# A change to a kernel

A Trainium2 kernel in raw Bass. Each change is traced through the code before it is run; then its result is given, and at the end why.

## The inputs

From the reference program:

~~~python
D_MODEL = 1024
BATCH = 1
SEQ = 1024
DEPTH = 1
HEAD_DIM = 64
N_Q_HEADS = 16
N_KV_HEADS = 4
Q_PER_KV = N_Q_HEADS // N_KV_HEADS
ATTN_WIDTH = N_Q_HEADS * HEAD_DIM
KV_WIDTH = N_KV_HEADS * HEAD_DIM
DILATED_PATTERNS = ((128, 1), (512, 4), (2048, 16))
ATTN_BLOCK = 128
ROPE_THETA = 10000.0
SSM_HEADS = 16
SSM_HEAD_DIM = 64
SSM_WIDTH = SSM_HEADS * SSM_HEAD_DIM
SSM_STATE = 128
SSM_GROUPS = 2
SSM_HEADS_PER_GROUP = SSM_HEADS // SSM_GROUPS
BC_WIDTH = SSM_GROUPS * SSM_STATE
CONV_WIDTH = 4
CONV_CHANNELS = SSM_WIDTH + 2 * BC_WIDTH
SSD_CHUNK = 128
DT_MIN = 0.001
DT_MAX = 0.1
A_INIT_MIN = 1.0
A_INIT_MAX = 16.0
MIX_WIDTH = ATTN_WIDTH + SSM_WIDTH
IN_SPLITS = (
    ATTN_WIDTH,
    ATTN_WIDTH + KV_WIDTH,
    ATTN_WIDTH + 2 * KV_WIDTH,
    ATTN_WIDTH + 2 * KV_WIDTH + CONV_CHANNELS,
    ATTN_WIDTH + 2 * KV_WIDTH + CONV_CHANNELS + SSM_WIDTH,
)
IN_PROJ_COLS = IN_SPLITS[-1] + SSM_HEADS
D_FF = 2816
MACARON_WEIGHT = 0.5
NORM_EPS = 1e-6
~~~

The reference program's inputs, by name, type and shape:

~~~text
x: float32 [1, 1024, 1024]
positions: int32 [1, 1024]
ffn1_pre_norm: float32 [1, 1024]
ffn1_w_gate: float32 [1, 1024, 2816]
ffn1_w_up: float32 [1, 1024, 2816]
ffn1_w_down: float32 [1, 2816, 1024]
ffn1_post_norm: float32 [1, 1024]
mix_pre_norm: float32 [1, 1024]
w_in: float32 [1, 1024, 4112]
conv_w: float32 [1, 4, 1536]
conv_b: float32 [1, 1536]
dt_bias: float32 [1, 16]
a_log: float32 [1, 16]
d_skip: float32 [1, 16]
ssm_norm: float32 [1, 1024]
w_out: float32 [1, 2048, 1024]
mix_post_norm: float32 [1, 1024]
ffn2_pre_norm: float32 [1, 1024]
ffn2_w_gate: float32 [1, 1024, 2816]
ffn2_w_up: float32 [1, 1024, 2816]
ffn2_w_down: float32 [1, 2816, 1024]
ffn2_post_norm: float32 [1, 1024]
~~~

## The kernel

This version passes the check below. Parts that the changes do not touch are left out, as marked.

~~~python
from contextlib import ExitStack
import numpy as np
import concourse.bass as bass
from concourse import mybir
F32 = mybir.dt.float32
FR = mybir.dt.float32r
I32 = mybir.dt.int32
ALU = mybir.AluOpType
ACT = mybir.ActivationFunctionType
P = 128
S = 1024
D = 1024
KT = D // P
# ... lines 14 to 19 left out
HD = 64
HEADS = 16
KVH = 4
CH = S // P
XBC_T = 12
Z_T = 8
X0 = 4
EARLY_Z = 4
MIX_T = 16
ATT_T = 8
GROUPS = 2
# ... lines 31 to 33 left out
CONVW, CONVB, SSMN, DSK, INVF, EPSC = 48, 96, 108, 116, 124, 125
NCOLS = 126
# ... lines 36 to 48 left out
def build(nc, a):
    with ExitStack() as ctx:
        sems = {}
        def sem(name):
            if name[:3] in ("f1_", "f2_"):
                name = "ff_" + name[3:]
            if name not in sems:
                sems[name] = ctx.enter_context(nc.semaphore(name))
            return sems[name]
        map_base = -(-nc.sbuf_base // 64) * 64
        def at(name, kb, shape, dt=F32):
            return nc.alloc_sbuf_tensor_at(name, shape, dt, offset=map_base + int(kb * KB))
        def wait(eng, name, value):
            if not isinstance(value, int) or value > 0:
                eng.wait_ge(sem(name), value + (FFN_COUNTS[name[3:]] if name[:3] == "f2_" else 0))
# ... lines 64 to 66 left out
        acth = at("act_hi", 96, [P, 2, S], FR)
        actl = at("act_lo", 104, [P, 2, S], FR)
# ... lines 69 to 71 left out
        raww = at("raw_tile", 152, [P, KT, P])
# ... lines 73 to 114 left out
        cols = at("cols", 206, [P, NCOLS])
# ... lines 116 to 134 left out
        vall = at("v_all", 142, [P, CH, 256])
        dtr = at("dt_raw", 151, [P, CH, HEADS])
# ... lines 137 to 145 left out
        vwh = at("v_weights_hi", 96, [P, KT, 272], FR)
        vwl = at("v_weights_lo", 104.5, [P, KT, 272], FR)
        xbc = at("xbc", 96, [P, XBC_T, S])
        yt = at("y_features", 112, [P, 8, S])
        cv = at("conv_in", 206.75, [P, 2, S + 4])
# ... lines 151 to 156 stand in the diff
        xw = at("x_to_end", 88, [P, HEADS, HD])
        st = at("state", 92, [P, HEADS, HD])
        xt = at("x_tokens", 172, [P, HEADS, HD])
        ya = at("y_tokens", 176, [P, HEADS, HD])
        yo = at("y_off", 180, [P, HEADS, HD])
        rows = at("cum_rows", 184, [P, HEADS, P])
        hp = at("state_decayed", 206.75, [P, HEADS, HD])
        bt = at("b_tokens", 210.75, [P, GROUPS, P])
        cbm = at("cb_causal", 211.75, [P, GROUPS, P])
        small = {n: at(n, 144 + 0.5 * i, [P, CH, HEADS]) for i, n in enumerate(
            ["dt_x", "dt_abs", "dt_e", "dt_u", "dt_ln", "dt_c", "dt", "adt", "acs", "eac", "tmp", "wend", "chd", "cst"])}
# ... lines 168 to 173 stand in the diff
        psum = ctx.enter_context(nc.psum_tensor("psum", [P, 8, 512], F32))
        def banks(b, n=1):
            return psum[:, b:b + n, :].rearrange("p b n -> p (b n)")
# ... lines 177 to 179 left out
        mixed = nc.dram_tensor("attention_scratch", (ATT_T, P, S), F32).ap()
# ... lines 181 to 190 left out
        class Plan:
            def __init__(self):
                self.steps, self.lines = {}, {}
            def add(self, engine, line, step, cost, *after):
                self.steps[step] = (engine, cost, [x for x in after if x])
                self.lines.setdefault((engine, line), []).append(step)
            def order(self, rank):
                done, free, end, order = dict.fromkeys(self.lines, 0), {}, {}, {}
# ... lines 199 to 230 left out
        def rstd_act_rows(act, t, bank=4):
            act.wait_ge(sem("rstd_row_mm"), RSTD[t])
            act.copy(rb[:], banks(bank, 2)).then_inc(sem("rstd_rb"), 1)
# ... lines 234 to 236 left out
        def rstd_dve(v, t):
# ... lines 238 to 240 left out
            v.tensor_tensor(diag[:], ident[:].unsqueeze(1).to_broadcast([P, CH, P]),
                            rc[:].unsqueeze(2).to_broadcast([P, CH, P]), ALU.mult).then_inc(sem("rstd_diag"), 1)
# ... lines 243 to 248 left out
        def post_act(act, t, done, base):
            for h in range(NH2):
                for d in range(KT):
                    n = past(t, "a_sq") + h * KT + d
                    wait(act, done, base + h * KT + d + 1)
# ... lines 254 to 257 left out
        def turn_sp(sp, t, src, dst, after=lambda k: None):
# ... lines 259 to 269 left out
        def turn_dve(v, t, post, pre, after=lambda k: None):
# ... lines 271 to 304 left out
        def turn_act(act, t, post, pre, after=lambda k: None, first=lambda: None):
# ... lines 306 to 335 left out
        def ffn_sp(sp, p, wgu, wd, src):
# ... lines 337 to 369 left out
            sp.dma_start(raww[:], wd[FT - 2]).then_inc(sem(p + "_d_in0"), 16)
        def product_pe(pe, o, w_hi, w_lo, a_hi, a_lo, more=False):
# ... lines 372 to 489 left out
        def down_pe(pe, p, i, h, slots=(wh, wl, acth, actl)):
            w_h, w_l, a_h, a_l = slots
            for d in range(KT):
                u = 16 * i + 8 * h + d
                wait(pe, p + "_acc", u - 3)
                o, x = banks(4 + d % 4), slice(h * HALF, (h + 1) * HALF)
                for s in range(2):
                    pe.matmul(o, w_h[:, s, d, :], a_h[:, s, x], start=(s == 0), stop=False)
                    pe.matmul(o, w_h[:, s, d, :], a_l[:, s, x], start=False, stop=False)
                    mm = pe.matmul(o, w_l[:, s, d, :], a_h[:, s, x], start=False, stop=(s == 1))
                mm.then_inc(sem(p + "_down_mm"), 1)
        def down_dve(v, p, i, first, last=False, t=None, between=lambda h, d: None):
# ... lines 502 to 526 left out
        def gu_hi(act, p, n):
# ... lines 528 to 530 left out
            act.copy(guh[:, n % 2], gul_raw[:, n % 2]).then_inc(sem(p + "_gu_hi"), 1)
# ... lines 532 to 535 left out
        def d_hi(act, p, i, s):
# ... lines 537 to 539 left out
            act.copy(wh[:, s], down_raw(i, s)).then_inc(sem(p + "_d_hi"), 1)
# ... lines 541 to 547 left out
        def ffn_act(act, p, t, pre):
# ... lines 549 to 553 left out
            def plain(u):
# ... lines 555 to 559 left out
                act.copy(acth[:, s, half(h)], tu[:]).then_inc(sem(p + "_act_hi"), 1)
# ... lines 561 to 576 left out
            act.copy(s1_hi[:], s1_raw[:]).then_inc(sem(p + "_s_act"), 1)
            wait(act, p + "_s_dve", 8)
            act.copy(s2_hi[:], s2_raw[:]).then_inc(sem(p + "_s_act"), 1)
# ... lines 580 to 582 left out
            for k in range(KH):
                act.activation(nh[:, k, half(0)], d3[:, k, :], ACT.Copy, scale=gain(k)).then_inc(sem(p + "_s_act"), 1)
# ... lines 585 to 587 left out
            for n in range(2):
                act.copy(s4_hi[n][:], s4_raw[:, 2 * n:2 * n + 2, :]).then_inc(sem(p + "_s_act"), 1)
            def v_hi(i, s, n):
                wait(act, f"{p}_v{n + 1}_in", at_tile(i, s, 16, 16))
                act.copy(b_hi[:, n], v_raw[:, n]).then_inc(sem(p + "_t_hi"), 1)
            def sum_hi(i, s, n, to, of):
                wait(act, p + "_t_raw", at_tile(i, s, 4, n))
                act.copy(to, of).then_inc(sem(p + "_t_hi"), 1)
            def g2_hi(i, s):
                wait(act, p + "_g_in", at_tile(i, s, 16, 16))
                wait(act, p + "_seven", at_tile(i, s, 7, 0))
                act.copy(b_hi[:, 2], g_raw[:, 1]).then_inc(sem(p + "_t_hi"), 1)
# ... lines 600 to 607 left out
            def tile(i, s, more):
# ... lines 609 to 611 left out
                def act_hi(x, h):
                    wait(act, p + "_read", at_tile(i, s, 11, 11 if h else 8))
                    wait(act, p + "_down_mm", 16 * i - 8 + 8 * h)
                    act.copy(acth[:, s, half(h)], x[:]).then_inc(sem(p + "_act_hi"), 1)
                wait(act, p + "_seven", at_tile(i, s, 7, 1))
                wait(act, p + "_act_lo", 4 * i + 2 * s - 1)
                act.copy(e1[:], banks(0)).then_inc(sem(p + "_s_out"), 1)
# ... lines 619 to 657 left out
            for k in range(KH):
                act.activation(nh[:, k, half(0)], s1_raw[:, k, :], ACT.Copy, scale=gain(k)).then_inc(sem(p + "_s_act"), 1)
# ... lines 660 to 664 left out
        def ffn_dve(v, p, t, pre):
            def gain(k):
                return cols[:, pre + k:pre + k + 1]
            def plain(u, fill=lambda n: None):
# ... lines 669 to 682 left out
                v.tensor_tensor(actl[:, s, x], tu[:], acth[:, s, x].bitcast(F32), ALU.subtract).then_inc(sem(p + "_act_lo"), 1)
# ... lines 684 to 958 left out
        def half_rms_act(act, e, h, bank):
            act.wait_ge(sem("rstd_sum_cols"), RSTD[e])
            act.activation(rc0[:, 4 * h:4 * h + 4], psum[:, bank, 4 * h:4 * h + 4], ACT.Sqrt, bias=cols[:, EPSC:EPSC + 1],
                           scale=1.0 / D).then_inc(sem("rstd_rms"), 1)
# ... lines 963 to 972 left out
        def half_rb_act(act, e, h, bank):
            act.wait_ge(sem("rstd_row_mm"), RSTD[e])
            act.copy(rb[:, half(h)], banks(bank)).then_inc(sem("rstd_rb"), 1)
# ... lines 976 to 978 left out
        def tail_pe(pe, p, t, step, e):
# ... lines 980 to 996 left out
            elif step in ("down_first", "down_hi", "down_lo", "down"):
# ... lines 998 to 1012 left out
                if step in ("down_lo", "down"):
                    wait(pe, p + "_act_lo", 4 * i + 2 * h + 2)
                    pe.matmul(o, wh[:, 1, d, :], actl[:, 1, x], start=False, stop=True).then_inc(sem(p + "_down_mm"), 1)
# ... lines 1016 to 1036 left out
        def tail_dve(v, p, t, step, e, post, pre=None):
# ... lines 1038 to 1104 left out
        def tail_act(act, p, t, step, e, pre=None):
# ... lines 1106 to 1111 left out
            elif step == "act_hi":
# ... lines 1113 to 1115 left out
                act.copy(acth[:, e[0] % 2, half(h)], tu[:]).then_inc(sem(p + "_act_hi"), 1)
# ... lines 1117 to 1169 left out
        def rope_tables_act(act):
            act.wait_ge(sem("rope_step"), 8)
            act.activation(cosq[:], ang[:], ACT.Sin, scale=0.5).then_inc(sem("rope_sin"), 1)
# ... lines 1173 to 1186 left out
        def w_hi(act, q, n, slot, used):
            act.wait_ge(sem(q + "_w_in"), 16 * n)
            wait(act, q + "_mm", used)
            act.copy(wh[:, slot], raww[:]).then_inc(sem(q + "_w_hi"), 1)
        def w_lo(v, q, n, slot):
            v.wait_ge(sem(q + "_w_hi"), n + 1 if q == "at" else n)
            v.tensor_tensor(wl[:, slot], raww[:], wh[:, slot].bitcast(F32), ALU.subtract).then_inc(sem(q + "_w_lo"), 1)
# ... lines 1194 to 1201 left out
        NEXT_TILES = TILES[3:]
        THROUGH = [1 + max(n for n, (f, _) in enumerate(TILES) if f == g) for g in range(KVH)]
        FILL = ([("q", *e) for e in NEXT_TILES] + [("z", t) for t in range(EARLY_Z)] + [("x", t) for t in range(XBC_T)]
# ... lines 1205 to 1207 left out
        def xz_count(f, h):
            return 2 * (f - len(NEXT_TILES)) + h + 1
# ... lines 1210 to 1220 left out
        def first_group_steps(add):
# ... lines 1222 to 1234 left out
            for h in range(NH2):
# ... lines 1236 to 1241 left out
                for t in range(3):
                    done = ("first", h, KT - 1) if h or t < 2 else ("first_k", KT - 1)
# ... lines 1244 to 1249 left out
                for c in range(4 * h, 4 * h + 4):
                    add("PE", "v", ("v", c), 3.0, ("v_w_lo",), ("lo", "t1", h, KT - 1), ("acc", 1, 5),
                        ("v_read", c - 2) if c > 1 else None)
                    add("DVE", "v", ("v_read", c), 0.5, ("v", c), ("rc", f"t1_pre{h}"))
        def ssd_steps(add):
            add("DVE", "prep", ("prep", 0), 0.7, ("v_lo", KVH - 1), ("exp", *SCORES[-1]))
            add("ACT", "prep", ("prep_e", 0), 1.6, ("prep", 0))
            add("DVE", "prep", ("prep", 1), 0.9, ("prep_e", 0))
            add("ACT", "prep", ("prep_e", 1), 0.6, ("prep", 1))
            add("DVE", "prep", ("prep", 2), 0.7, ("prep_e", 1))
            add("PE", "prep", ("cum",), 1.0, ("prep", 2), ("low", *BLOCKS[-1]))
            add("DVE", "prep", ("prep", 3), 0.7, ("cum",))
            add("SP", "prep", ("cum_out",), 5.0, ("prep", 3))
            add("ACT", "prep", ("prep_e", 2), 0.9, ("prep", 3))
            add("DVE", "prep", ("prep", 4), 0.2, ("prep_e", 2))
            for c in range(CH):
                def was(step, n=1):
# ... lines 1267 to 1292 stand in the diff
        def mixer_plan():
            plan = Plan()
            add = plan.add
            tail_steps(add, "t1")
            first_group_steps(add)
# ... lines 1298 to 1304 stand in the diff
                w = f + 3
                if f:
                    weights(w, last[f - 2] if f > 1 else ("first", 1, KT - 1))
                for h in range(NH2):
# ... lines 1309 to 1313 left out
                    for q in range(PARTS):
                        add("PE", "fill", ("part", f, h, q), 0.68, ("w_lo", w) if q + h == 0 else None,
                            free if q == 0 else None)
                    last[f] = ("part", f, h, PARTS - 1)
                    taken[f, h] = ("evict", f, h)
                    if kind == "q":
                        add("DVE", "pieces", ("evict", f, h), 0.69, last[f], row[h])
                        add("POOL", "cos", ("cos", f, h), 1.33, ("evict", f, h), ("qk_lo", e[0] - 1, 5))
                    elif kind == "z":
                        add("DVE", "pieces", ("evict", f, h), 0.69, last[f], ("z_out", e[0] - 2) if e[0] > 1 else None)
                    else:
                        add("DVE", "pieces", ("evict", f, h), 0.69, last[f], ("conv", e[0] - 2, 3) if e[0] > 1 else None,
                            ("score", 2, CH - 1, 3))
                if kind == "q":
                    for h in range(NH2):
                        add("PE", "fill", ("rot", f, h), 0.78, taken[f, 1], ("evict", f, h), taken[f, 0])
                        add("DVE", "pieces", ("sin", f, h), 1.4, ("rot", f, h), ("cos", f, h))
                        taken[f, 1] = row[h] = ("sin", f, h)
                elif kind == "z":
                    add("SP", "z", ("z_out", e[0]), 5.0, ("evict", f, 1))
                else:
                    for j in range(4):
                        add("DVE", "conv", ("conv", e[0], j), 1.27, ("conv", e[0], j - 1) if j else ("evict", f, 1),
                            ("x_silu", e[0] - 3) if j == 0 and e[0] > 2 else None, ("qk_lo", KVH - 1, 5))
                    add("ACT", "x_silu", ("x_silu", e[0]), 1.05, ("conv", e[0], 3), ("att_out", KVH - 1))
# ... lines 1339 to 1347 stand in the diff
            for g in range(KVH):
                add("ACT", "v", ("v_hi", g), 0.6, ("values", g - 1, CH - 1, CH - 1) if g else ("v_read", CH - 1),
                    None if g else ("x_out", "t1", 1, KT - 1))
                add("DVE", "v", ("v_lo", g), 0.69, ("v_hi", g))
                for n in range(6):
# ... lines 1353 to 1368 stand in the diff
                add("ACT", "high", ("high", g, i, j), 0.58, ("turn", g, i, j),
                    ("values", *BLOCKS[n - 2]) if n > 1 else None)
                add("DVE", "low", ("low", g, i, j), 0.69, ("high", g, i, j))
                add("PE", "values", ("values", g, i, j), 0.46, ("low", g, i, j), ("v_lo", g),
                    ("end", *UNITS[u - 1]) if u else None)
            for u, (g, i) in enumerate(UNITS):
                add("ACT", "end", ("end_lo", g, i), 0.6, ("values", g, i, i), ("end", *UNITS[u - 1]) if u else None)
                add("DVE", "end", ("end", g, i), 0.8, ("end_lo", g, i), ("att_out", g - 1) if g and i == 0 else None)
                if i == CH - 1:
                    add("SP", "out", ("att_out", g), 4.0, ("end", g, i))
            rank = dict(TAIL_RANK)
            rank |= {("PE", "score"): 1, ("PE", "turn"): 2, ("PE", "values"): 3, ("PE", "fill"): 9, ("DVE", "pieces"): 1,
                    ("DVE", "weights"): 8, ("ACT", "weights"): 8, ("DVE", "conv"): 7, ("ACT", "qk"): 6, ("DVE", "qk"): 6}
            rank |= {("PE", x): 1 for x in ("xT", "cb", "st_mm", "yo", "yT", "cum")} | {("PE", "yd"): 2}
            rank |= {("DVE", x): 1 for x in ("off", "out", "state", "skip", "prep")} | {("ACT", "tokens"): 1}
            rank |= {("DVE", x): 2 for x in ("cbm", "xd")} | {("DVE", "mix"): 3, ("DVE", "diff"): 4, ("DVE", "mixed"): 7}
# ... lines 1385 to 1406 left out
        def tile_pe(pe, f, h, part):
            w, x, bank = f + 3, half(h), fill_bank(f, h)
            if part == 0:
# ... lines 1410 to 1415 left out
                else:
                    pe.wait_ge(sem("xz_read"), xz_count(*user))
# ... lines 1418 to 1421 left out
            if part == PARTS - 1:
                mm.then_inc(sem("xz_mm"), 1)
        FIRST_BANKS = ((0, 3), (1, 6), (2, 7))
        def first_pe(pe, step, e):
            i = TAIL
            if step == "first":
# ... lines 1428 to 1435 left out
                for t in range(3 if h else 2):
                    w_h, w_l = (wh[:, 0], wl[:, 0]) if t == 2 else (guh[:, 0, t], guh[:, 1, t])
# ... lines 1438 to 1495 left out
        def first_act(act, step, e):
            if step == "q_hi":
                act.wait_ge(sem("at_first_in"), 16)
                wait(act, "f1_gu_mm", 7)
                act.copy(guh[:, 0, e[0]], rawg[:, e[0]]).then_inc(sem("at_w_hi"), 1)
            elif step == "v_w_hi":
# ... lines 1502 to 1504 left out
                act.copy(vwh[:], vraw[:]).then_inc(sem("v_w_hi"), 1)
# ... lines 1506 to 1532 left out
        def att_pe(pe):
            def score(g, i, hh):
                n = 32 * g + 4 * i + hh
                if i == 0:
                    pe.wait_ge(sem("at_qk_lo"), 6 * g + 3 + hh)
# ... lines 1538 to 1546 left out
            def turn(g, i, j):
                n = NT * g + cnt(i, j)
                if n == 0:
                    pe.wait_ge(sem("v_read"), 2 * CH)
# ... lines 1551 to 1588 left out
        def att_w_hi(act, w):
# ... lines 1590 to 1592 left out
            else:
# ... lines 1594 to 1596 left out
                else:
                    act.wait_ge(sem("xz_mm"), 2 * used + 2)
            act.copy(wh[:, w % 2], raww[:]).then_inc(sem("at_w_hi"), 1)
        def own(hh):
            return slice(64 * (hh % 2), 64 * (hh % 2) + 64)
        def qk_hi(act, g, n):
# ... lines 1603 to 1606 left out
            if n < 2:
                wait(act, "at_score", 32 * (g - 1))
                act.copy(kh[g % 2][own(g + n), :], qn[own(g), 2, :]).then_inc(sem("at_qk_hi"), 1)
            else:
                hh = n - 2
                if g:
                    act.wait_ge(sem("at_score"), 32 * g - 3 + hh)
                act.copy(qst[own(hh), hh, :], qn[own(hh), hh // 2, :]).then_inc(sem("at_qk_hi"), 1)
        def qk_lo(v, g, n):
# ... lines 1616 to 1619 left out
            else:
                hh = n - 2
                v.tensor_tensor(qst[own(hh + 1), hh, :], qn[own(hh), hh // 2, :], qst[own(hh), hh, :].bitcast(F32),
                                ALU.subtract).then_inc(sem("at_qk_lo"), 1)
        def att_act(act):
# ... lines 1625 to 1630 left out
            def high(g, i, j):
# ... lines 1632 to 1634 left out
                act.copy(pth[:, n % 2].rearrange("p a d -> p (a d)"), banks(4 + n % 2)).then_inc(sem("at_t_hi"), 1)
            for step, *e in MIXER["ACT"]:
# ... lines 1637 to 1640 left out
                elif step == "exp":
# ... lines 1642 to 1646 left out
                elif step == "qk_hi":
                    qk_hi(act, *e)
                elif step == "v_hi":
                    if e[0] == 0:
                        act.wait_ge(sem("v_read"), 2 * CH)
                        act.wait_ge(sem("half_out"), 16 * past_half("t3", 0, KT))
                    wait(act, "at_pv", NT * e[0])
                    act.copy(vg[:, :, 0, :], vall[:, :, e[0] * HD:(e[0] + 1) * HD]).then_inc(sem("at_v_hi"), 1)
                elif step == "w_hi":
                    att_w_hi(act, e[0])
# ... lines 1657 to 1663 stand in the diff
                    act.wait_ge(sem("sd_cb_mm"), CH)
                    out_a_hi(act, *e)
                else:
                    ssd_act(act, step, *e)
        def unit_end_act(act, g, i):
            act.wait_ge(sem("at_pv"), NT * g + cnt(i, i) + 1)
            wait(act, "at_ov_add", 2 * (8 * g + i))
            act.copy(ovt[:], psum[64:128, 6, :]).then_inc(sem("at_ov_lo"), 1)
        def unit_end_dve(v, g, i):
            v.wait_ge(sem("at_ov_lo"), 8 * g + i + 1)
            if i == 0:
                wait(v, "att_out", 16 * g)
            for par in range(2):
                ov = psum[0:64, 6, :].rearrange("p (t a q) -> p t a q", t=2, a=2)[:, :, par, :]
# ... lines 1678 to 1695 left out
        def att_dve(v):
# ... lines 1697 to 1701 left out
            def recip(g, i, hh):
# ... lines 1703 to 1711 left out
            for step, *e in MIXER["DVE"]:
# ... lines 1713 to 1716 left out
                elif step == "max":
                    if e == [0, 0, 0]:
                        v.wait_ge(sem("v_in"), 32)
                        v.wait_ge(sem("v_mm"), CH)
# ... lines 1721 to 1758 left out
        def att_pool(gp):
            def norm(g, i, hh):
# ... lines 1761 to 1778 left out
        def tile_dve(v, f, h):
            kind, t = FILL[f]
            n = xz_count(f, h)
            v.wait_ge(sem("xz_mm"), n)
# ... lines 1783 to 1794 left out
        def conv_dve(v, t, j):
# ... lines 1796 to 1798 left out
            if j == 0:
                v.wait_ge(sem("xz_read"), xz_count(X_FILL + t, 1))
# ... lines 1801 to 1806 left out
        def x_silu(act, t):
            if t == 0:
                act.wait_ge(sem("att_out"), 16 * KVH)
            act.wait_ge(sem("xz_out"), t + 1)
            act.activation(xbc[:, t, :], ct[:, t % 3, :], ACT.Silu).then_inc(sem("xz_silu"), 1)
        def flat(x):
            return x.rearrange("p a b -> p (a b)")
        def prep_dve(v, part):
# ... lines 1815 to 1845 left out
            elif part == 3:
                v.wait_ge(sem("sp_cum"), 1)
                v.tensor_copy(flat(sm["cst"]), psum[:, 5, 2 * P:3 * P]).then_inc(sem("sp_step"), 1)
                v.tensor_copy(flat(sm["acs"]), psum[:, 5, 0:P]).then_inc(sem("sp_step"), 1)
                v.wait_ge(sem("sp_step"), 13)
                v.tensor_tensor(flat(sm["tmp"]), psum[:, 5, P:2 * P], flat(sm["acs"]), ALU.subtract).then_inc(sem("sp_step"), 1)
# ... lines 1852 to 1854 left out
        def prep_act(act, part):
            sm = small
            if part == 0:
                act.wait_ge(sem("sp_step"), 3)
                act.activation(sm["dt_e"][:], sm["dt_abs"][:], ACT.Exp, scale=-1.0).then_inc(sem("sp_act"), 1)
# ... lines 1860 to 1863 left out
            else:
                act.wait_ge(sem("sp_step"), 13)
                act.activation(flat(sm["eac"]), flat(sm["acs"]), ACT.Exp).then_inc(sem("sp_act"), 1)
                act.wait_ge(sem("sp_step"), 14)
                act.activation(flat(sm["wend"]), flat(sm["tmp"]), ACT.Exp).then_inc(sem("sp_act"), 1)
                act.activation(flat(sm["chd"]), psum[:, 5, P:2 * P], ACT.Exp).then_inc(sem("sp_act"), 1)
        def prep_pe(pe):
            pe.wait_ge(sem("sp_step"), 11)
            pe.wait_ge(sem("at_t_lo"), NT * KVH)
            f = flat(small["adt"])
            pe.matmul(psum[:, 5, 0:P], tri[:], f, start=True, stop=True)
            pe.matmul(psum[:, 5, P:2 * P], ones[:], f, start=True, stop=True)
            pe.matmul(psum[:, 5, 2 * P:3 * P], f, tri[:], start=True, stop=True).then_inc(sem("sp_cum"), 1)
        def row_of(t, c):
            return small[t][:, c, :].unsqueeze(2).to_broadcast([P, HEADS, HD])
        def chunk(t, c):
            return xbc[:, t, c * P:(c + 1) * P]
        def ssd_pe(pe, step, c=0):
            if step == "cum":
                prep_pe(pe)
            elif step == "xT":
# ... lines 1885 to 1888 left out
                for t in range(8):
                    mm = pe.transpose(banks(0, 2)[:, t * P:(t + 1) * P], chunk(X0 + t, c), ident[:])
                mm.then_inc(sem("sd_x_mm"), 1)
# ... lines 1892 to 1898 stand in the diff
                    mm = pe.transpose(psum[:, 2, (2 + g) * P:(3 + g) * P], chunk(g, c), ident[:])
                mm.then_inc(sem("sd_cb_mm"), 1)
            elif step == "yo":
                pe.wait_ge(sem("sd_st"), c)
                for g in range(GROUPS):
                    mm = pe.matmul(banks(6 + g), chunk(2 + g, c), flat(st[:, 8 * g:8 * g + 8, :]), start=True, stop=True)
                mm.then_inc(sem("sd_yo_mm"), 1)
            elif step == "yd":
# ... lines 1907 to 1910 left out
                wait(pe, "sd_yt", c)
                for e in range(HEADS):
                    if e == 8:
                        pe.wait_ge(sem("sd_mt"), 2 * c + 2)
                    mm = pe.matmul(banks(4, 2)[:, e * HD:(e + 1) * HD], mt[c % 2][:, e, :], xd[c % 2][:, e, :],
                                   start=True, stop=True)
                mm.then_inc(sem("sd_yd_mm"), 1)
            elif step == "st_mm":
                pe.wait_ge(sem("sd_xw"), c + 1)
                pe.wait_ge(sem("sd_bt"), c + 1)
                if c == 0:
                    pe.wait_ge(sem("at_ov_add"), 16 * KVH)
                    pe.wait_ge(sem("xz_read"), xz_count(*bank_seven()))
                wait(pe, "sd_yo", c)
                for g in range(GROUPS):
                    mm = pe.matmul(banks(6 + g), bt[:, g, :], flat(xw[:, 8 * g:8 * g + 8, :]), start=True, stop=True)
                mm.then_inc(sem("sd_st_mm"), 1)
            else:
                pe.wait_ge(sem("sd_y"), c + 1)
                for t in range(8):
                    mm = pe.transpose(banks(4, 2)[:, t * P:(t + 1) * P], flat(ya[:, 2 * t:2 * t + 2, :]), ident[:])
                mm.then_inc(sem("sd_y_mm"), 1)
        def ssd_dve(v, step, c):
            if step == "prep":
                prep_dve(v, c)
            elif step == "diff":
# ... lines 1937 to 1939 left out
                                ALU.subtract).then_inc(sem("sd_diff"), 1)
            elif step == "xd":
                v.wait_ge(sem("sd_xt"), c + 1)
# ... lines 1943 to 1954 stand in the diff
                wait(v, "sd_yd_mm", c - 1)
                for g in range(GROUPS):
                    v.tensor_tensor(mt[c % 2][:, 8 * g:8 * g + 8, :], dec[:, 8 * g:8 * g + 8, :],
                                    cbm[:, g, :].unsqueeze(1).to_broadcast([P, 8, P]), ALU.mult)\
                     .then_inc(sem("sd_mt"), 1)
            elif step == "off":
# ... lines 1961 to 1966 left out
            elif step == "out":
                wait(v, "sd_yo", c)
                v.wait_ge(sem("sd_yd_mm"), c + 1)
                wait(v, "sd_y_mm", c)
                if c:
                    v.tensor_tensor(flat(ya), banks(4, 2), flat(yo), ALU.add).then_inc(sem("sd_y"), 1)
                else:
# ... lines 1974 to 1984 stand in the diff
                    v.wait_ge(sem("sd_hp"), c)
                    v.tensor_tensor(flat(st), banks(6, 2), flat(hp), ALU.add).then_inc(sem("sd_st"), 1)
                else:
                    v.tensor_copy(flat(st), banks(6, 2)).then_inc(sem("sd_st"), 1)
        def ssd_act(act, step, c):
            if step == "prep_e":
                prep_act(act, c)
            elif step == "decay":
                act.wait_ge(sem("sd_diff"), c + 1)
# ... lines 1994 to 1999 stand in the diff
                wait(act, "sd_xw", c)
                act.copy(flat(xt), banks(0, 2)).then_inc(sem("sd_xt"), 1)
        def decayed_pool(g, c):
# ... lines 2003 to 2006 left out
        def to_end_pool(g, c):
            g.wait_ge(sem("sd_xt"), c + 1)
            wait(g, "sd_st_mm", c)
            if c == 0:
# ... lines 2011 to 2027 stand in the diff
            if n < ATT_T:
                act.wait_ge(sem(f"wo_m_in{s}"), 16 * i + 16)
# ... lines 2030 to 2038 stand in the diff
        def out_sp(sp):
            def z(t):
                if t >= 2:
                    sp.wait_ge(sem("gt_z"), t - 1)
                sp.dma_start(zr[:, t % 2, :], zscr[t]).then_inc(sem(f"gt_z_in{t % 2}"), 16)
            def w(n):
# ... lines 2045 to 2051 stand in the diff
            for f, n in ((z, 0), (z, 1), (w, 2), (m, 2), (m, 3), (z, 2), (w, 3), (z, 3), (z, 4), (m, 4), (z, 5), (w, 4),
                         (z, 6), (m, 5), (z, 7), (w, 5), (m, 6), (w, 6), (m, 7)):
                f(n)
            for n in range(7, MIX_T):
                w(n)
        def out_pe(pe):
            for i in range(OUT_PAIRS):
                pe.wait_ge(sem("wo_d_lo"), 2 * i + 2)
                pe.wait_ge(sem("wo_act_lo"), 2 * i + 2)
                if i == 0:
# ... lines 2062 to 2068 stand in the diff
                        rstd_pe_rows(pe, "gt0", 0)
                        rstd_pe_cols(pe, "gt_sum", 8, 2)
                    elif (i, h) == (3, 0):
                        pe.wait_ge(sem("rstd_rb"), RSTD["gt0"])
                        rstd_pe_rows(pe, "gt1", 0)
        def out_act(act):
            def square(t):
# ... lines 2076 to 2078 left out
                act.activation(gsq[:, t % 2, :], yt[:, t, :], ACT.Square).then_inc(sem("gt_sq"), 1)
# ... lines 2080 to 2082 left out
            def weight(n):
                out_w_hi(act, n)
                out_a_hi(act, n)
            act.wait_ge(sem("xz_mm"), xz_count(len(FILL) - 1, 1))
# ... lines 2087 to 2124 left out
        def gate_pool(g):
# ... lines 2126 to 2134 left out
            for t in range(8):
                s = t % 2
                if t == 0:
                    g.wait_ge(sem("sd_yt"), CH)
                g.wait_ge(sem("gt_silu"), t + 1)
                g.tensor_tensor(yt[:, t, :], yt[:, t, :], zr[:, s, :], ALU.mult).then_inc(sem("gt_z"), 1)
# ... lines 2141 to 2145 left out
        def _(sp):
            sp.dma_start(cols[:], a["cols"]).then_inc(sem("cols_in"), 16)
# ... lines 2148 to 2170 left out
            sp.dma_start(raww[:], a["w_att"][2]).then_inc(sem("at_w_in"), 16)
            for step, *e in MIXER["SP"]:
# ... lines 2173 to 2176 left out
                elif step == "att_out":
                    g = e[0]
                    sp.wait_ge(sem("at_ov_add"), 16 * g + 16)
                    sp.dma_start(mixed[2 * g:2 * g + 2].rearrange("t p s -> p t s"), attg[:])\
                      .then_inc(sem("att_out"), 16)
                elif step == "w_in":
                    sp.wait_ge(sem("at_w_lo"), e[0])
                    sp.dma_start(raww[:], a["w_att"][e[0]]).then_inc(sem("at_w_in"), 16)
                elif step == "z_out":
                    t = e[0]
                    sp.wait_ge(sem("xz_read"), xz_count(FILL.index(("z", t)), 1))
                    sp.dma_start(zscr[t], zt[:, t % 2, :]).then_inc(sem(f"z_out{t % 2}"), 16)
                elif step == "cum_out":
                    sp.wait_ge(sem("sp_step"), 12)
                    sp.dma_start(cum, flat(small["cst"])).then_inc(sem("cum_out"), 16)
                elif step == "cum_rows":
# ... lines 2193 to 2195 left out
                    else:
                        sp.wait_ge(sem("cum_out"), 16)
                        sp.wait_ge(sem("at_ov_add"), 16 * KVH)
                    src = cum[c * HEADS:(c + 1) * HEADS].rearrange("h l -> (h l)").unsqueeze(0)
                    sp.dma_start(flat(rows), src.to_broadcast([P, HEADS * P])).then_inc(sem("sd_rows_in"), 16)
                elif step == "out_w_in":
                    n = e[0]
                    if n:
                        sp.wait_ge(sem("wo_d_lo"), n)
                    else:
                        sp.wait_ge(sem("at_w_lo"), 3 + len(FILL))
# ... lines 2207 to 2215 stand in the diff
                sp.dma_start(gul_raw[:, n], a["gu2"][n]).then_inc(sem(f"f2_gu_in{n}"), 16)
            sp.wait_ge(sem("wo_down_mm"), 16 * (OUT_PAIRS - 1))
            for n in range(2):
                sp.dma_start(wl_raw[:, n], a["d2"][n]).then_inc(sem(f"f2_d_in{n}"), 16)
# ... lines 2220 to 2224 left out
            for step, *e in END["SP"]:
# ... lines 2226 to 2261 left out
        def _(v):
            v.wait_ge(sem("cols_in"), 16 * 2)
            v.tensor_scalar(hcols[:], cols[:, 0:48], 0.5, None, ALU.mult).then_inc(sem("half_cols"), 1)
# ... lines 2265 to 2359 left out
~~~

## The check

Each version is built for the chip and then run in the instruction-level simulator with its race detector on. The run must end, and the outputs must be finite and agree with the reference within bounds. A version can fail by a data race, a semaphore race, a deadlock, NaN or inf, wrong values, a read of memory that it has not written, or a refusal by the build. The simulator fills memory that was never written with NaN and refuses most reads of bytes that still belong to an earlier tile.

## Change 1, to the kernel above

~~~diff
--- before.py
+++ after.py
@@ -151,6 +151,7 @@
         ct = at("conv_out", 172, [P, 3, S])
         zt = at("z_scaled", 214.78125, [P, 2, S])
         mixs = at("mixed_stream", 6, [P, 2, S])
+        mix0 = at("mixed_first", 72, [P, 2, S])
         dec = at("decay", 64, [P, HEADS, P])
         mt = [at("mix_t", 72, [P, HEADS, P]), at("mix_t_odd", 196, [P, HEADS, P])]
         xd = [at("x_dt", 80, [P, HEADS, HD]), at("x_dt_odd", 84, [P, HEADS, HD])]
@@ -168,6 +169,7 @@
         arow = at("a_row", 151.625, [P, 2, HEADS])
         zr = at("z_in", 214.78125, [P, 2, S])
         gsq = at("gate_squares", 48, [P, 2, S])
+        out_first = (at("tile_hi_first", 172, [P, 2, KT, P], FR), at("tile_lo_first", 180, [P, 2, KT, P], FR), acth, actl)
         out_slots = [(wh, wl, acth, actl),
                      (at("tile_hi_odd", 14, [P, 2, KT, P], FR), at("tile_lo_odd", 22, [P, 2, KT, P], FR),
                       at("act_hi_odd", 30, [P, 2, S], FR), at("act_lo_odd", 38, [P, 2, S], FR))]
@@ -1267,26 +1269,28 @@
                     return (step, c - n) if c >= n else None
                 silus, done = ("x_silu", XBC_T - 1), ("end", *UNITS[-1])
                 add("SP", "rows", ("cum_rows", c), 5.0, ("diff", c - 1) if c else ("cum_out",), done)
-                add("DVE", "diff", ("diff", c), 2.25, ("cum_rows", c), was("mix"), done)
-                add("ACT", "decay", ("decay", c), 4.0, ("diff", c))
+                add("DVE", "diff", ("diff", c), 2.7, ("cum_rows", c), was("mix"), done)
+                add("ACT", "decay", ("decay", c), 3.85, ("diff", c))
                 add("PE", "xT", ("xT", c), 1.25, silus, was("tokens"))
                 add("PE", "cb", ("cb", c), 0.93, silus, was("cbm"))
-                add("ACT", "tokens", ("tokens", c), 1.15, ("xT", c), was("xd"), was("xw"))
-                add("DVE", "xd", ("xd", c), 1.22, ("tokens", c), ("prep", 2), was("yd", 2))
-                add("DVE", "cbm", ("cbm", c), 0.84, ("cb", c), was("st_mm"), was("mix"))
-                add("DVE", "mix", ("mix", c), 2.44, ("decay", c), ("cbm", c), was("yd", 2))
+                add("ACT", "tokens", ("tokens", c), 1.1, ("xT", c), was("xd"), was("xw"))
+                add("ACT", "bt", ("bt", c), 0.4, ("cb", c), was("st_mm"))
+                add("ACT", "scaled_x", ("scaled_x", c), 2.1, ("xT", c), ("prep_e", 2))
+                add("DVE", "xd", ("xd", c), 1.6, ("tokens", c), ("prep", 2), was("yd", 2))
+                add("DVE", "cbm", ("cbm", c), 0.42, ("bt", c), was("mix"))
+                add("DVE", "mix", ("mix", c), 3.0, ("decay", c), ("cbm", c), was("yd", 2))
                 if c:
                     add("PE", "yo", ("yo", c), 1.77, ("state", c - 1))
                     add("DVE", "off", ("off", c), 1.22, ("yo", c), ("prep_e", 2), ("out", c - 1))
                 add("PE", "yd", ("yd", c), 3.52, ("xd", c), ("mix", c), was("skip"), ("prep", 4))
                 add("DVE", "out", ("out", c), 1.22, ("yd", c), ("off", c) if c else None, was("yT"))
                 add("PE", "yT", ("yT", c), 1.25, ("out", c))
-                add("DVE", "skip", ("skip", c), 2.0, ("yT", c))
+                add("DVE", "skip", ("skip", c), 1.22, ("yT", c), ("scaled_x", c))
                 if c < CH - 1:
                     add("POOL", "xw", ("xw", c), 2.3, ("tokens", c), was("st_mm"), ("prep", 4))
                     if c:
                         add("POOL", "hp", ("hp", c), 3.0, ("state", c - 1))
-                    add("PE", "st_mm", ("st_mm", c), 1.77, ("xw", c), ("cbm", c), ("off", c) if c else ("evict", *bank_seven()))
+                    add("PE", "st_mm", ("st_mm", c), 1.77, ("xw", c), ("bt", c), ("off", c) if c else ("evict", *bank_seven()))
                     add("DVE", "state", ("state", c), 1.22, ("st_mm", c), ("hp", c) if c else None)
         def bank_seven():
             return [(f, h) for f in range(len(FILL)) for h in range(NH2) if fill_bank(f, h) == 7][-1]
@@ -1298,7 +1302,7 @@
             def weights(w, before):
                 add("SP", "weights", ("w_in", w), 4.0, ("w_lo", w - 1))
                 add("ACT", "weights", ("w_hi", w), 1.05, ("w_in", w), before)
-                add("DVE", "weights", ("w_lo", w), 1.22, ("w_hi", w))
+                add("DVE", "weights", ("w_lo", w), 1.35, ("w_hi", w))
             last, taken = {}, {}
             row = [("first_sin", 2, 1)] * 2
             for f, (kind, *e) in enumerate(FILL):
@@ -1339,9 +1343,9 @@
             for n in range(2):
                 f = len(FILL) + n
                 add("SP", "weights", ("out_w_in", n), 4.0, ("out_w_lo", n - 1) if n else ("w_lo", f + 2))
-                add("ACT", "weights", ("out_w_hi", n), 1.05, ("out_w_in", n), last[f - 2])
+                add("ACT", "weights", ("out_w_hi", n), 1.05, ("out_w_in", n), ("yT", CH - 1), ("xd", CH - 1))
                 add("DVE", "weights", ("out_w_lo", n), 1.22, ("out_w_hi", n))
-                add("SP", "mixed", ("mixed_in", n), 4.0, last[len(FILL) - 1], ("att_out", KVH - 1))
+                add("SP", "mixed", ("mixed_in", n), 4.0, ("yd", CH - 2), ("att_out", KVH - 1))
                 add("ACT", "mixed", ("out_a_hi", n), 1.05, ("mixed_in", n), ("yo", CH - 1), ("cb", CH - 1))
                 add("DVE", "mixed", ("out_a_lo", n), 1.22, ("out_a_hi", n))
             ssd_steps(add)
@@ -1353,16 +1357,16 @@
                     add("ACT", "qk", ("qk_hi", g, n), 1.05, ("sin", THROUGH[g] - 4, 1) if g else ("first_sin", 2, 1),
                         (("score", g - 1, CH - 1, n - 2) if n > 1 else ("score", g - 2, CH - 1, 3) if g > 1 else None) if g
                         else ("x_out", "t1", 1, KT - 1))
-                    add("DVE", "qk", ("qk_lo", g, n), 1.22, ("qk_hi", g, n))
+                    add("DVE", "qk", ("qk_lo", g, n), 1.4, ("qk_hi", g, n))
             for n, (g, i, hh) in enumerate(SCORES):
                 w, u = i + 1, CH * g + i
                 add("PE", "score", ("score", g, i, hh), 0.114 * w if w > 1 else 0.18,
                     ("max", *SCORES[n - 2]) if n > 1 else None, ("qk_lo", g, hh + 2) if i == 0 else None,
                     ("turn", *UNITS[u - 2], UNITS[u - 2][1]) if u > 1 else None)
-                add("DVE", "max", ("max", g, i, hh), 0.14 + 0.125 * w, ("score", g, i, hh), ("mask_in",), ("v", CH - 1))
-                add("ACT", "exp", ("exp", g, i, hh), 0.27 + 0.105 * w, ("max", g, i, hh))
+                add("DVE", "max", ("max", g, i, hh), 0.24 + 0.133 * w, ("score", g, i, hh), ("mask_in",), ("v", CH - 1))
+                add("ACT", "exp", ("exp", g, i, hh), 0.48 + 0.107 * w, ("max", g, i, hh))
                 add("DVE", "recip", ("recip", g, i, hh), 0.17, ("exp", g, i, hh))
-                add("POOL", "norm", ("norm", g, i, hh), 0.34 + 0.086 * w, ("recip", g, i, hh))
+                add("POOL", "norm", ("norm", g, i, hh), 0.36 + 0.116 * w, ("recip", g, i, hh))
             for n, (g, i, j) in enumerate(BLOCKS):
                 u = CH * g + i
                 add("PE", "turn", ("turn", g, i, j), 0.62, ("norm", g, i, 3), ("low", *BLOCKS[n - 2]) if n > 1 else None)
@@ -1657,7 +1661,8 @@
                 elif step == "x_silu":
                     x_silu(act, *e)
                 elif step == "out_w_hi":
-                    act.wait_ge(sem("xz_mm"), xz_count(len(FILL) - 2 + e[0], 1))
+                    act.wait_ge(sem("sd_y_mm"), CH)
+                    act.wait_ge(sem("sd_xw"), CH - 1)
                     out_w_hi(act, *e)
                 elif step == "out_a_hi":
                     act.wait_ge(sem("sd_yo_mm"), CH - 1)
@@ -1892,7 +1897,7 @@
             elif step == "cb":
                 pe.wait_ge(sem("xz_silu"), XBC_T)
                 pe.wait_ge(sem("at_max"), ALL_SCORES)
-                wait(pe, "sd_bt", c)
+                wait(pe, "sd_cbm", c)
                 for g in range(GROUPS):
                     pe.matmul(psum[:, 2, g * P:(g + 1) * P], chunk(g, c), chunk(2 + g, c), start=True, stop=True)
                 for g in range(GROUPS):
@@ -1943,12 +1948,10 @@
                 wait(v, "sd_yd_mm", c - 1)
                 v.tensor_tensor(xd[c % 2][:], xt[:], row_of("dt", c), ALU.mult).then_inc(sem("sd_xd"), 1)
             elif step == "cbm":
-                v.wait_ge(sem("sd_cb_mm"), c + 1)
+                v.wait_ge(sem("sd_bt"), c + 1)
                 wait(v, "sd_mt", 2 * c)
                 v.tensor_tensor(cbm[:], psum[:, 2, 0:2 * P].rearrange("p (g l) -> p g l", g=GROUPS),
                                 tri[:].unsqueeze(1).to_broadcast([P, GROUPS, P]), ALU.mult).then_inc(sem("sd_cbm"), 1)
-                wait(v, "sd_st_mm", c)
-                v.tensor_copy(flat(bt), psum[:, 2, 2 * P:4 * P]).then_inc(sem("sd_bt"), 1)
             elif step == "mix":
                 v.wait_ge(sem("sd_exp"), c + 1)
                 v.wait_ge(sem("sd_cbm"), c + 1)
@@ -1974,11 +1977,9 @@
                     v.tensor_copy(flat(ya), banks(4, 2)).then_inc(sem("sd_y"), 1)
             elif step == "skip":
                 v.wait_ge(sem("sd_y_mm"), c + 1)
-                for t in range(8):
-                    op = v.scalar_tensor_tensor(out=yt[:, t, c * P:(c + 1) * P], in0=chunk(X0 + t, c),
-                                                scalar=cols[:, DSK + t:DSK + t + 1], in1=banks(4, 2)[:, t * P:(t + 1) * P],
-                                                op0=ALU.mult, op1=ALU.add)
-                op.then_inc(sem("sd_yt"), 1)
+                v.wait_ge(sem("sd_dx"), c + 1)
+                y = yt[:, :, c * P:(c + 1) * P]
+                v.tensor_tensor(y, banks(4, 2).rearrange("p (t l) -> p t l", t=8), y, ALU.add).then_inc(sem("sd_yt"), 1)
             else:
                 v.wait_ge(sem("sd_st_mm"), c + 1)
                 if c:
@@ -1994,6 +1995,16 @@
                 act.activation(flat(dec), flat(dec), ACT.Relu, scale=-1.0).then_inc(sem("sd_held"), 1)
                 act.wait_ge(sem("sd_held"), c + 1)
                 act.activation(flat(dec), flat(dec), ACT.Exp, scale=-1.0).then_inc(sem("sd_exp"), 1)
+            elif step == "bt":
+                act.wait_ge(sem("sd_cb_mm"), c + 1)
+                wait(act, "sd_st_mm", c)
+                act.copy(flat(bt), psum[:, 2, 2 * P:4 * P]).then_inc(sem("sd_bt"), 1)
+            elif step == "scaled_x":
+                act.wait_ge(sem("sd_x_mm"), c + 1)
+                for t in range(8):
+                    y = yt[:, t, c * P:(c + 1) * P]
+                    op = act.activation(y, y, ACT.Copy, scale=cols[:, DSK + t:DSK + t + 1])
+                op.then_inc(sem("sd_dx"), 1)
             else:
                 act.wait_ge(sem("sd_x_mm"), c + 1)
                 wait(act, "sd_xd", c)
@@ -2011,17 +2022,21 @@
                 g.wait_ge(sem("sp_step"), 15)
             g.tensor_tensor(xw[:], xt[:], row_of("wend", c), ALU.mult).then_inc(sem("sd_xw"), 1)
         OUT_PAIRS = MIX_T // 2
+        def out_slot(i):
+            return out_slots[i % 2] if i else out_first
         def out_w_hi(act, n):
             i, s = n // 2, n % 2
             act.wait_ge(sem("wo_d_in"), 16 * n + 16)
             wait(act, "wo_down_mm", 16 * (i - 1))
-            act.copy(out_slots[i % 2][0][:, s], raww[:]).then_inc(sem("wo_d_hi"), 1)
+            act.copy(out_slot(i)[0][:, s], raww[:]).then_inc(sem("wo_d_hi"), 1)
         def out_w_lo(v, n):
-            w_h, w_l = out_slots[n // 2 % 2][:2]
+            w_h, w_l = out_slot(n // 2)[:2]
             v.wait_ge(sem("wo_d_hi"), n + 1)
             v.tensor_tensor(w_l[:, n % 2], raww[:], w_h[:, n % 2].bitcast(F32), ALU.subtract)\
              .then_inc(sem("wo_d_lo"), 1)
         def mixed_tile(n):
+            if n < 2:
+                return mix0[:, n, :]
             return mixs[:, n % 2, :] if n < ATT_T else yt[:, n - ATT_T, :]
         def out_a_hi(act, n):
             i, s = n // 2, n % 2
@@ -2030,9 +2045,9 @@
             else:
                 act.wait_ge(sem("gt_y"), n - ATT_T + 1)
             wait(act, "wo_down_mm", 16 * (i - 1))
-            act.copy(out_slots[i % 2][2][:, s, :], mixed_tile(n)).then_inc(sem("wo_act_hi"), 1)
+            act.copy(out_slot(i)[2][:, s, :], mixed_tile(n)).then_inc(sem("wo_act_hi"), 1)
         def out_a_lo(v, n):
-            a_h, a_l = out_slots[n // 2 % 2][2:]
+            a_h, a_l = out_slot(n // 2)[2:]
             v.wait_ge(sem("wo_act_hi"), n + 1)
             v.tensor_tensor(a_l[:, n % 2, :], mixed_tile(n), a_h[:, n % 2, :].bitcast(F32), ALU.subtract)\
              .then_inc(sem("wo_act_lo"), 1)
@@ -2045,7 +2060,10 @@
                 sp.wait_ge(sem("wo_d_lo"), n)
                 sp.dma_start(raww[:], a["w_out"][n]).then_inc(sem("wo_d_in"), 16)
             def m(n):
-                sp.wait_ge(sem("wo_act_lo"), n - 1)
+                if n < 4:
+                    sp.wait_ge(sem("xz_mm"), xz_count(len(FILL) - 1, 1))
+                else:
+                    sp.wait_ge(sem("wo_act_lo"), n - 1)
                 sp.dma_start(mixs[:, n % 2, :], mixed[n]).then_inc(sem(f"wo_m_in{n % 2}"), 16)
             for s in range(2):
                 sp.wait_ge(sem(f"z_out{s}"), 16 * (Z_T // 2))
@@ -2062,7 +2080,7 @@
                     pe.wait_ge(sem("sd_yt"), CH)
                     pe.wait_ge(sem("sd_yo"), CH - 1)
                 for h in range(NH2):
-                    down_pe(pe, "wo", i, h, out_slots[i % 2])
+                    down_pe(pe, "wo", i, h, out_slot(i))
                     if (i, h) == (1, 0):
                         rstd_pe_cols(pe, "gt_sum", 4, 2)
                     elif (i, h) == (2, 0):
@@ -2207,9 +2225,9 @@
                     sp.dma_start(raww[:], a["w_out"][n]).then_inc(sem("wo_d_in"), 16)
                 else:
                     n = e[0]
-                    sp.wait_ge(sem("xz_mm"), xz_count(len(FILL) - 1, 1))
+                    sp.wait_ge(sem("sd_yd_mm"), CH - 1)
                     sp.wait_ge(sem("att_out"), 16 * KVH)
-                    sp.dma_start(mixs[:, n, :], mixed[n]).then_inc(sem(f"wo_m_in{n}"), 16)
+                    sp.dma_start(mix0[:, n, :], mixed[n]).then_inc(sem(f"wo_m_in{n}"), 16)
             out_sp(sp)
             sp.wait_ge(sem("wo_act_lo"), MIX_T)
             for n in range(2):
~~~

### Trace

1. Hunks in order.
- `mix0` at KB 72, [P,2,S] fp32, KB 72-80.
- `out_first`: hi KB 172-180, lo KB 180-188, with `acth`, `actl`.
- `ssd_steps`: costs; new ACT lines `bt`, `scaled_x`; `cbm` and `st_mm` follow `bt`; `skip` follows `scaled_x`.
- `w_lo`, `qk_lo`, `max`, `exp`, `norm`: costs.
- Plan: `out_w_hi` after `yT` 7 and `xd` 7; `mixed_in` after `yd` 6.
- `out_w_hi` waits `sd_y_mm` 8, `sd_xw` 7 instead of `xz_mm`.
- PE `cb` waits `sd_cbm` c instead of `sd_bt` c (bank 2).
- DVE `cbm` waits `sd_bt`; the `bt` copy leaves DVE.
- `skip`: one add into `yt`, waits `sd_dx`.
- ACT gains `bt` (bank 2) and `scaled_x` (in place on `yt`).
- `out_slot`, `mixed_tile`, `m(n)`, `down_pe`, `mixed_in`: pair 0 uses `out_first`, `mix0`.

2. Bank 2. PE `cb` c, then ACT `bt` (`sd_cb_mm` c+1), then DVE `cbm` (`sd_bt` c+1), then `cb` c+1 (`sd_cbm` c+1). The Trainium skill, PSUM page, says two engines in one bank and quadrant collide even when both read; this chain keeps all three apart for c = 0, 4, 7. The removed `wait(v, "sd_st_mm", c)` moved with the copy: `bt` 7 needs `sd_st_mm` 7, given by c = 0..6. An ACT read of PSUM into SBUF is legal.

3. The first write of `bt` (KB 210.75, inside `cv`, KB 206.75 to 214.78). `cb` waits `xz_silu` 12, which follows `xz_out` 12, so the convolution's reads precede it.

4. Is `yt` the x part of `xbc`? `xbc` tile 4 starts at 96 + 16 = 112, where `yt` starts, 8 tiles of 4 KB. So `yt[:, t]` is `chunk(X0 + t)`. `x_silu` writes these bytes under the name `xbc`; `scaled_x` is now the first access under `yt`, and it is a read. Does that read another tile's bytes? Both are fixed placements by `alloc_sbuf_tensor_at`. The printed code already reads across names: `act.copy(guh..., gul_raw...)` beside `wl_raw` loads and `wl` share the same style, but their placements are left out, so the rule for such aliases is not settled here. The bytes are written by `x_silu` with the intended values; a residual risk remains.

5. Readers of the x chunk before it is scaled. The old `skip` read is gone; the printed remaining reader is PE `xT` c, and `scaled_x` waits `sd_x_mm` c+1, carried by the last transpose. `cb` and `yo` read tiles 0..3 only. `skip` waits `sd_dx` c+1 from the last of 8 activations, on disjoint tiles. Value: y + D·x, as the old `in0*scalar + in1`. Shapes: `y` [128,8,128] and `banks(4,2)` as [128,8,128]; one PSUM input. Whether the builder takes Copy with a pointer scale is answered by `ACT.Copy, scale=gain(k)`, which returns a `cols` column in the FFN. Neighbours on ACT: `tokens` touches banks 0-1 and `xt`, `decay` touches `dec`; no shared bytes.

6. `mix0` over `mt[0]` (KB 72-80). `mt[0]` serves c = 0, 2, 4, 6. The last read is `yd` 6, which brings `sd_yd_mm` to 7 = CH-1, the DMA's wait. Its last writes, `mix` 6, precede `yd` 6 through `sd_mt` 14. `mix` 7 uses `mt[1]` at KB 196. `dec` ends at 72, `xd[0]` starts at 80. Closed by `sp.wait_ge(sem("sd_yd_mm"), CH - 1)`.

7. `out_first[0]`, KB 172-180, covers `xt` and `ya`. `ya`: read by `yT` 7, closed by `sd_y_mm` 8. `xt`: POOL readers closed by `sd_xw` 7; DVE `xd` 7 precedes `yd` 7 if the left-out lines 1907-1910 wait `sd_xd`, then `out` 7 (`sd_yd_mm` 8), then `yT` 7 (`sd_y` 8). `yd` reads `xd`, and the plan lists that edge. ACT's own write `tokens` 7 precedes `xd` 7 through `sd_xt` 8.

8. `out_first[1]`, KB 180-188, covers `yo` and the first half of `rows`. `out_w_lo` waits `wo_d_hi`, so it follows `sd_y_mm` 8. `yo` is last read by `out` 7, before `yT` 7. `rows` is last read by `diff` 7, then `sd_diff` 8, `decay`, `sd_exp` 8, `mix` 7, `sd_mt` 16, `yd` 7. No later `cum_rows` exists. Ordered.

9. Does anything overwrite KB 172-188 or 72-80 before `down_pe` pair 0 and `out_a_lo` finish? The printed out-phase names sit at 6-46, 48-56, 214.78; the accumulators' placements are left out.

10. `wh`/`wl` are now first written by pair 2, which waits `wo_down_mm` 16, that is pair 0 done. Pair 0 follows every fill matmul in PE order; the Trainium skill, PSUM page, states matmuls complete in program order. The dropped `xz_mm` wait is covered.

11. `acth`/`actl` KB 96-112 cover `xbc` tiles 0..3. `out_a_hi` keeps `sd_yo_mm` 7 and `sd_cb_mm` 8.

12. `mixs` reuse. `m(2)`, `m(3)` are now first writers and carry the old `xz_mm` wait. `m(4)` overwrites slot 0, last read by `out_a_hi` 2 and `out_a_lo` 2: `wo_act_lo` 3 after lo 0, 1, 2. Correct; `m(7)` needs 6, after lo 5.

13. Semaphores `wo_m_in0/1`. `mixed_in` 0 raises `wo_m_in0` to 16; `out_a_hi` 0 waits for 16 (i = 0). `m(2)` raises the same semaphore to 32. Before, `m(2)` waited `wo_act_lo` 1, which follows `out_a_hi` 0, hence the wait at 16. Is there still such an order? SP's sequence in `out_sp`: `z_out` waits, z0, z1, w2, m2, m3. `z(0)`, `z(1)` have no wait. `w(2)` waits `wo_d_lo` 2: `out_w_lo` 1, after `out_w_hi` 1 on ACT.

14. So the order exists only if ACT issues `out_a_hi` 0 and 1 before `out_w_hi` 1. In the plan `out_a_hi` n is ready after `mixed_in` n, `yo` 7, `cb` 7; `mixed_in` follows `yd` 6 at cost 4.0 each. `out_w_hi` 0 needs `yT` 7, reached after `yd` 7 (3.52), `out` 7, `yT` 7, about 6 or more units after `yd` 6. `out_w_hi` 1 then needs `out_w_lo` 0 and `out_w_in` 1 (4.0), about 13 or more units after `yd` 6. Both `mixed_in` end by about 8 units even in series, and `yo` 7 precedes `out` 7. So `out_a_hi` 0 and 1 come before `out_w_hi` 1 in ACT's stream. ACT passes both waits at 16 before issuing that copy; `wo_d_hi` 2, `wo_d_lo` 2 follow, and SP issues `m(2)` afterwards. `Plan.order` is left out, but the margin is several units.

15. Later values: `m(4)` (to 48) waits `wo_act_lo` 3, after `out_a_hi` 2 passed 32; `m(5)` waits 4. Unambiguous.

16. Deadlock. `bt` c depends on `cb` c and `st_mm` c-1; `scaled_x` on `xT` c; each code wait matches a plan edge or an earlier step. `sd_xw` 7 precedes `st_mm` 6, `state` 6, `yo` 7, `yT` 7. `out_w_hi` uses `sd_y_mm` 8, matching `yT` 7. No cycle.

17. Weighing. No fault is certain. The riskiest items are the `wo_m_in` increments by `m(2)`/`m(3)`, closed through `sp.wait_ge(sem("wo_d_lo"), n)` in `w(2)` and ACT's plan order; then the first read under `yt` of bytes written as `xbc`; then the early overlays of `out_first`, closed by `sd_y_mm` 8. The forecast is a pass, with a refused aliased read or a semaphore race as the next possibilities.

Verdict before the run: it passes the check (chance of passing: 66 in 100).

### Result

The version read memory that it had not written, or went out of bounds.

~~~text
RuntimeError: Attempt to read data for sbuf tensor y_features_137 (id: 94) accessed memory that's potentially conflicting with
  - xbc_136 (line 60, 
~~~

## Trying a fix

Step 4 found it but left it unsettled: `scaled_x` reads under `y_features` (`y_features_137`, id 94) bytes written as `xbc` (`xbc_136`, line 60; the message is cut there). `act.activation(y, y, ...)` must read `chunk(X0 + t, c)` and still write `yt`; `skip` then reads bytes written under `yt`.

~~~diff
--- before.py
+++ after.py
@@ -2004,5 +2004,5 @@
                 for t in range(8):
                     y = yt[:, t, c * P:(c + 1) * P]
-                    op = act.activation(y, y, ACT.Copy, scale=cols[:, DSK + t:DSK + t + 1])
+                    op = act.activation(y, chunk(X0 + t, c), ACT.Copy, scale=cols[:, DSK + t:DSK + t + 1])
                 op.then_inc(sem("sd_dx"), 1)
             else:
~~~

The read now names the tensor that `x_silu` wrote, and the write takes the same bytes for `yt`, as the old `skip` did in one instruction. Bytes, counts and waits are unchanged. The main risk is `skip`, whose one write spans eight strided pieces: if ownership were kept by whole extents, a later `scaled_x` read of `xbc` would be refused. A semaphore race on `wo_m_in0` could also have been hidden. A pass is more likely. Chance of passing: 80 in 100.

The patched version passed the check.

The run confirms that reading `chunk(X0 + t, c)` satisfies the check, and that neither the strided write of `skip` nor `wo_m_in0` draws an error there; the patched version was not run on a chip. The patch only quiets the check: bytes, values, waits and order stay as they were, since `yt[:, t]` and `chunk(X0 + t)` share addresses. It takes back no part of the change.

## Why change 1 failed

The deciding rule is the simulator's, stated in the check: it refuses most reads of bytes that still belong to an earlier tile, whatever values they hold.

Before the change, `skip` read `in0=chunk(X0 + t, c)` and wrote `out=yt[...]`, so the first access under `yt` was a write.

The changed version and the patched one read the same bytes after `sd_x_mm`, so by the code only the checker objects; neither was run on a chip.

The trace in hindsight. Step 4 found the alias and the exact access: "`scaled_x` is now the first access under `yt`, and it is a read." It then declined to conclude: "the rule for such aliases is not settled here." The check's description settles it.

The step's supposed precedent was false. The printed copy reads `gul_raw`, and the printed DMA writes `gul_raw` under that same name, so it is no read across names. The reads that follow the `wl_raw` loads are not printed under that name, so they show no precedent either. The step also leaned on the bytes holding the intended values, but the values do not enter the rule.

The removed `skip` lines showed the convention: a read as `xbc` and a write as `yt`.

Step 17's "No fault is certain" was false: it ranked this read second, below the `wo_m_in` semaphore question, although it occurs on every schedule. Step 14's "only if" was too strong: `out_a_lo` 1 before `out_w_lo` 1 on DVE would also put `m(2)` and `m(3)` after both waits at 16, because `out_a_lo` 1 waits `wo_act_hi` 2. Step 9's list of printed placements leaves out `raw_tile` at KB 152-156, `yt` at 112-144 and `acth`/`actl` at 96-112; none of them meets its two ranges. The patched version keeps the `m(2)`/`m(3)` lines unchanged and passed the check.

To carry over. When a change adds a read of a tensor placed with `alloc_sbuf_tensor_at` over another one, find the name under which those bytes were last written. If the bytes still belong to the other, earlier tensor, the simulator refuses most such reads, even where the values are right.
